# A change to a kernel

A Trainium2 kernel in Tile for eight cores. Each change is traced through the code before it is run; then its result is given, and at the end why.

## The inputs

From the reference program:

~~~python
D_MODEL = 1024
BATCH = 1
SEQ = 512
DEPTH = 2
GRID_W = 64
CTX_LEN = 256
ROPE_THETA = 10000.0
NORM_EPS = 1e-6
SUBLN_EPS = 1e-5
LN_EPS = 1e-5
Q_BLOCK = 128
A_GROUPS = 8
A_WIDTH = D_MODEL // 2
A_GROUP_DIM = A_WIDTH // A_GROUPS
A_CHUNK = 128
B_HEADS = 4
B_HEAD_DIM = 64
B_V_DIM = 2 * B_HEAD_DIM
B_WIDTH = B_HEADS * B_V_DIM
B_QK = B_HEADS * 2 * B_HEAD_DIM
EVEN_IN = 3 * A_WIDTH + 2 * B_QK + 2 * B_WIDTH
EVEN_MIX = A_WIDTH + B_WIDTH
EVEN_SPLITS = (A_WIDTH, 2 * A_WIDTH, 3 * A_WIDTH, 3 * A_WIDTH + B_QK,
               3 * A_WIDTH + 2 * B_QK, 3 * A_WIDTH + 2 * B_QK + B_WIDTH)
C_HEADS = 8
C_NOPE = 128
C_ROPE = 64
C_V = 128
C_Q_RANK = 256
C_KV_RANK = 128
C_WIDTH = C_HEADS * C_V
ODD_IN = C_Q_RANK + C_KV_RANK + C_ROPE + C_WIDTH
ODD_SPLITS = (C_Q_RANK, C_Q_RANK + C_KV_RANK, C_Q_RANK + C_KV_RANK + C_ROPE)
N_EVEN = (DEPTH + 1) // 2
N_ODD = DEPTH // 2
kernel_name = 'hybrid_gmlp_diffattn_mla_prefix_dit'
F32 = jnp.float32
~~~

## The kernel

This version passes the check below. Parts that the changes do not touch are left out, as marked.

~~~python
import math
import numpy as np
import concourse.bass as bass
from concourse import mybir
from concourse.libnrt import PhysicalAddress, get_dma_mask_from_physical, logical_to_physical_core_id
BF = mybir.dt.bfloat16
FH = mybir.dt.float16
F32 = mybir.dt.float32
ACT = mybir.ActivationFunctionType
OP = mybir.AluOpType
AX = mybir.AxisListType
GROUPS = [list(range(8))]
CORES = ("core_a", "core_b", "hbm")
PAIRS = ("core_a", "core_b")
P = 128
LAM_INIT = 0.8 - 0.6 * math.exp(-0.3 * 0)
# ... lines 17 to 27 left out
def _tables():
    dim, gw = 64, 64
    half = dim // 2
# ... lines 31 to 48 left out
    for hf in range(2):
# ... lines 50 to 59 left out
        for hf in range(2):
# ... lines 61 to 73 left out
    sel[0, :64] = 1.0
    sel[1, 64:] = 1.0
# ... lines 76 to 83 stand in the diff
    nc = tc.nc
    hp_np, kr_np, mat_np = _tables()
    c_half = nc.inline_tensor(hp_np, name="c_half")
    c_kr = nc.inline_tensor(kr_np, name="c_kr")
    c_mat = nc.inline_tensor(mat_np, name="c_mat")
    pid = nc.sync.partition_id()
    half = pid % 2
    hb = pid // 2
    E = mybir.EngineType
    def after(dma, inst):
        tc.add_manual_dep(dma.ins, inst.ins.name,
                          mybir.DependencyInfo(mybir.DependencyClass.Sync, mybir.DependencyReason.DATA),
                          reason="paced load")
    from contextlib import ExitStack
    with ExitStack() as st:
        sb = st.enter_context(tc.sbuf_pool(name="sb", bufs=1))
        wk = st.enter_context(tc.sbuf_pool(name="wk", bufs=2))
        pbig = st.enter_context(tc.psum_pool(name="pbig", bufs=2))
        pacc = st.enter_context(tc.psum_pool(name="pacc", bufs=2))
        ptr = st.enter_context(tc.psum_pool(name="ptr", bufs=1))
# ... lines 104 to 107 left out
        def acc(name, shape=(P, 512), dt=F32):
            return pacc.tile(list(shape), dt, name=name, tag="acc")
        turn = [0]
        def trp(name, shape, dt=F32):
            n = int(np.prod(shape[1:])) * mybir.dt.size(dt)
            turn[0] ^= 1
            if turn[0] or n > 1536:
                turn[0] = 1
                return ptr.tile(list(shape), dt, name=name, tag="tr")
            return pts.tile(list(shape), dt, name=name, tag="ts")
        dz = sb.tile([P, P], BF, name="dz")
        def warm(n, out):
            for _ in range(n):
                nc.tensor.matmul(out, dz[:], dz[:], start=True, stop=True)
        def tile(name, shape, dt=F32, tag=None):
            return sb.tile(list(shape), dt, name=name, tag=tag or name)
# ... lines 124 to 136 stand in the diff
        A.dma_start(out=rowsA[0:16, :], in_=ins["norm_w"].rearrange("l (b c) -> (l b) c", c=P))
        A.dma_start(out=rowsA[16:22, :], in_=ins["ada_b"].rearrange("l (b c) -> (l b) c", c=P))
# ... lines 139 to 146 stand in the diff
        W = {}
# ... lines 148 to 162 stand in the diff
        G.memset(ones[:], 1.0)
        hones = tile("hones", [P, P], BF)
# ... lines 165 to 167 left out
        one1 = tile("one1", [1, P])
# ... lines 169 to 171 left out
        sel2 = cm2[0:2, 0:P]
        idb = tile("idb", [P, P], BF)
        G.tensor_copy(idb[:], idh)
        idf = tile("idf", [P, P])
        G.tensor_copy(idf[:], idh)
        def rsqrt_ms(out, ss, n, eps):
# ... lines 178 to 183 stand in the diff
        A.activation(out=cth[:], in_=condf[:], func=ACT.Tanh, scale=0.5)
# ... lines 185 to 190 stand in the diff
            warm(n, pmt[:, 8:136])
            for j in range(3):
# ... lines 193 to 225 stand in the diff
        xA = big("xA", (P, 2, 8, P), FH)
        xB = acc("xB", (P, 8, P), FH)
# ... lines 228 to 234 stand in the diff
                A.activation(out=junk[:], in_=xt[:, t, :], func=ACT.Square, accum_out=ss0[:, t:t + 1])
        def x_h(t):
            xh[t] = wk.tile([P, 1024], FH, name="xh", tag="xh", bufs=3)
            V.tensor_scalar(out=xh[t][:], in0=xt[:, t, :], scalar1=r0[:, t:t + 1], scalar2=None, op0=OP.mult)
# ... lines 239 to 264 stand in the diff
                               in1=vcA[:, 0:8].unsqueeze(2).to_broadcast([P, 8, 2]), op0=OP.add, op1=OP.mult)
        xm = tile("xm", [P, 8, 384], FH)
        kT = [tile("kT0", [P, 384], FH), tile("kT1", [P, 384], FH)]
        qT = tile("qT", [P, 384], FH)
        dk = acc("dk", (P, P))
# ... lines 270 to 276 stand in the diff
            for k in range(8):
                mm(ps, W[seg][:, k, :], xm[:, k, :], start=(k == 0), stop=(k == 7))
        def rope_rest(seg, ps, dst):
            pre = wk.tile([P, 256], FH, name="pre", tag="pre")
            A.copy(pre[:], ps[:, 0:256])
            A.copy(dst[:, 256:384], ps[:, 256:384])
            t1 = wk.tile([P, 256], F32, name="t1", tag="t1")
            V.tensor_tensor(out=t1[:], in0=ps[:, 0:256], in1=cosF, op=OP.mult)
            pr = acc("pr_" + seg, (P, 256))
# ... lines 286 to 293 stand in the diff
        gv = tile("gv", [P, 3, P])
        st_ = tile("st_", [P, 2, 3])
        ps = acc("ps_av", (P, 3, P))
        for t in range(3):
            for k in range(8):
                mm(ps[:, t, :], xm[:, k, t * P:(t + 1) * P], W["av"][:, k, :], start=(k == 0), stop=(k == 7))
        for t in range(3):
# ... lines 301 to 334 stand in the diff
        for f in range(2):
            nc.sync.dma_start(out=xown[48 * f:48 * f + 32, :], in_=xo_l[bass.ds(pid, 1), f, :, :].rearrange("s j d -> (s j) d"))
            nc.sync.dma_start(out=xown[48 * f + 32:48 * f + 48, :], in_=xo_c[bass.ds(pid, 1), f, :, :].rearrange("s j d -> (s j) d"))
        ckr = tile("ckr", [P, 2, 96])
# ... lines 339 to 345 stand in the diff
        sendA = tile("sendA", [P, 8, 48], BF)
        recA = tile("recA", [P, 8, 48], BF)
        recB = tile("recB", [P, 8, 48], BF)
        ev1 = tile("ev1", [P, 8, 3, 2])
        def send_cols(buf, t):
            return buf[:, 4 * t:4 * t + 4, 0:32] if t < 2 else buf[:, :, 32:48]
# ... lines 352 to 384 stand in the diff
            V.reciprocal(rc[:], sm[t][:])
            D = wk.tile([P, 2, P], BF, name="D", tag="D")
            V.tensor_scalar(out=D[:, 0, :], in0=idb[:], scalar1=rc[:, 0:1], scalar2=None, op0=OP.mult)
            V.tensor_scalar(out=D[:, 1, :], in0=idb[:], scalar1=rc[:, 1:2], scalar2=nlam[:], op0=OP.mult, op1=OP.mult)
            D0[t] = D
        pTs = {}
        def at_tr(t):
            pTs[t] = wk.tile([P, 2, 3, P], BF, name="pT", tag="pT")
            hn = 3 if t < 2 else 1
            for hf in range(2):
# ... lines 395 to 405 stand in the diff
            for hf in range(2):
# ... lines 407 to 419 stand in the diff
            nc.tensor.transpose(op_[:], on[:], idh)
            return V.scalar_tensor_tensor(out=send_cols(sendB, t), in0=tok_cols(op_[:], t), scalar=wsub[:],
                                          in1=tok_cols(zg[:, t * P:(t + 1) * P], t), op0=OP.mult, op1=OP.mult)
        def pair_send(cc, sem, dst, src):
            for arm in tc.SwitchCoreId([E.Pool], n=256):
                rank = arm.logical % 8
# ... lines 426 to 466 stand in the diff
        V.tensor_scalar(out=mom[:].rearrange("p a b -> p (a b)"), in0=ssum[:], scalar1=1.0 / 512, scalar2=None, op0=OP.mult)
        var = tile("var", [P, 3])
        V.tensor_tensor(out=var[:], in0=mom[:, 0, :], in1=mom[:, 0, :], op=OP.mult)
        V.tensor_tensor(out=var[:], in0=mom[:, 1, :], in1=var[:], op=OP.subtract)
# ... lines 471 to 550 stand in the diff
        w1v = ins["odd_w_in"][0].rearrange("(k p) c -> p k c", p=P)
        nc.sync.dma_start(out=W1[:], in_=w1v[:, :, 0:448])
        wkv = tile("wkv", [P, 256], BF)
        nc.sync.dma_start(out=wkv[:], in_=ins["c_wkv_b"][0])
        wq = tile("wq", [P, 2, 192], BF)
# ... lines 556 to 559 left out
        m1 = ev1[:].rearrange("p r j c -> p (r j) c")
# ... lines 561 to 568 stand in the diff
        for b in range(8):
# ... lines 570 to 575 stand in the diff
        ms = pts.tile([P, 96], F32, name="ms", tag="ts")
        for q in range(4):
# ... lines 578 to 602 stand in the diff
                            in1=rs[:].unsqueeze(1).to_broadcast([P, 2, 96]), op=OP.mult)
            for k in (2 * q, 2 * q + 1):
# ... lines 605 to 615 stand in the diff
            mm(msd[:, 1, :], hones[:], dsq[:, 1 + k, :], start=(k == 0), stop=(k == 1))
        lnd = tile("lnd", [P, 2, 96])
        A.activation(out=lnd[:], in_=msd[:], func=ACT.Ln, scale=1.0 / 128, bias=eps6[:])
        rd = tile("rd", [P, 2, 96])
        A.activation(out=rd[:], in_=lnd[:], func=ACT.Exp, scale=-0.5)
# ... lines 621 to 623 left out
        V.tensor_tensor(out=k1t[:], in0=krp[:], in1=ckr[:], op=OP.mult)
        V.tensor_tensor(out=skv[:, 1, :], in0=k1t[:, 0, :], in1=k1t[:, 1, :], op=OP.add)
        V.scalar_tensor_tensor(out=skv[:, 0, :], in0=dn[:, 0, :], scalar=vcB[:, 4:5], in1=rd[:, 0, :], op0=OP.mult, op1=OP.mult)
# ... lines 627 to 639 left out
        with tc.collective(replica_groups=GROUPS, shared_outs=[KV[:], CQ[:]], sems=2) as cc:
# ... lines 641 to 652 stand in the diff
        V.tensor_tensor(out=x1z[:], in0=x1[:].rearrange("p k (f j) -> p k f j", f=2)[:, :, :, 0:32],
# ... lines 654 to 659 left out
        for q in range(2):
# ... lines 661 to 666 stand in the diff
        kn = tile("kn", [P, 2, 384], FH)
# ... lines 668 to 674 left out
        ps = acc("ps_qn")
# ... lines 676 to 678 left out
        ps = acc("ps_qr")
        for k in range(2):
            mm(ps[:], wqr[:, k, :], cqT[k], start=(k == 0), stop=(k == 1))
        V.tensor_tensor(out=qr[:], in0=ps[:], in1=tab[:].rearrange("p s u f j -> p (s u f j)"), op=OP.mult)
        isq = (128 + 64) ** -0.5
        V1 = tile("V1", [P, 6, P], BF)
        sO = tile("sO", [P, 8, 64], BF)
        rO = tile("rO", [P, 8, 64], BF)
        S1, e1, sm1 = {}, {}, {}
        def l1_s(t):
            S1[t] = big("S1")
            for j in range(2):
                mm(S1[t][:, j, 0:384], qn[:, t * P:(t + 1) * P], kn[:, j, :], start=True, stop=False)
                mm(S1[t][:, j, 0:384], qr[:, t * P:(t + 1) * P], krT[:, 384 * j:384 * j + 384], start=False, stop=True)
        nm1 = {}
        def l1_max(t):
            nm = wk.tile([P, 1], F32, name="nm", tag="nm", bufs=4)
            V.reduce_max(out=nm[:], in_=S1[t][:, :, 0:384], axis=AX.XY, negate=True)
            nm8 = wk.tile([P, 1], F32, name="nm8", tag="nm8", bufs=4)
            V.tensor_scalar(out=nm8[:], in0=nm[:], scalar1=isq, scalar2=None, op0=OP.mult)
            nm1[t] = nm8
        def l1_exp(t):
            e = wk.tile([P, 2, 384], BF, name="e0", tag="e0")
            sm1[t] = wk.tile([P, 1], F32, name="sm1", tag="sm1")
            A.activation(out=e[:], in_=S1[t][:, :, 0:384], func=ACT.Exp, scale=isq, bias=nm1[t][:], accum_out=sm1[t][:])
            e1[t] = e
        D1, p1 = {}, {}
        def l1_diag(t):
            rc = wk.tile([P, 1], F32, name="rc1", tag="rc1")
# ... lines 708 to 723 stand in the diff
                mm(O[:], V1[:, j, :], p1[t][:, j // 3, j % 3, :], start=(j == 0), stop=(j == 5))
            A.copy(sO[:, 2 * t:2 * t + 2, :].rearrange("p s j -> p (s j)"), O[:])
        fall = tile("fall", [64, 8, 1024], BF, "Wo")
        G.memset(fall[:], 0.0)
        l1_s(0)
# ... lines 729 to 758 stand in the diff
        with tc.collective(replica_groups=GROUPS, shared_outs=[rO[:]], sems=1) as cc:
            (r,) = cc.sems
            inc = cc.remote_dma_broadcast_einops(rO[:], sO[:], remote_sem=r, rearrange="R p S f -> S p R f")
            H2 = [acc("H2a", (P, 4, 64)), acc("H2b", (P, 4, 64))]
            warm(24, H2[0][:].rearrange("p a b -> p (a b)")[:, 0:P])
            cc.wait_inc(r, inc, acquire=[rO[:]])
# ... lines 765 to 789 left out
        A.activation(out=ln2[:], in_=ss2p[:], func=ACT.Ln, scale=1.0 / 1024, bias=eps6[0:64, :])
        r2 = tile("r2", [64, 1])
        A.activation(out=r2[:], in_=ln2[:], func=ACT.Exp, scale=-0.5)
        A.activation(out=fo[:, 0:512], in_=fT[0][0:64, :, :].rearrange("p a b -> p (a b)"), func=ACT.Copy, scale=r2[:])
        V.tensor_scalar(out=fo[:, 512:1024], in0=fT[1][0:64, :, :].rearrange("p a b -> p (a b)"), scalar1=r2[:], scalar2=None, op0=OP.mult)
        ov = outs[0][0].rearrange("(f s j) d -> f j s d", f=2, s=8)
        with tc.collective(replica_groups=GROUPS, shared_outs=[fall[:]], sems=1) as cc:
            (r,) = cc.sems
# ... lines 798 to 800 left out
            for arm in tc.SwitchCoreId([E.Pool], n=256):
                rank = arm.logical % 8
                pa = PhysicalAddress.from_phys(logical_to_physical_core_id(arm.logical - rank, arm.node_id_4), node_id=arm.node_id_4)
                if rank:
                    cc.remote_dma(fall[:, rank, :], fo[:], remote_sem=r, pid=pa.pnc, routing_id=pa.rid,
                                  dma_engine_mask=get_dma_mask_from_physical(arm.pa.phys, pa.phys))
                else:
                    cc.wait_entry_barrier(synchronizes=[fall[:]])
                    cc.wait_inc(r, total, acquire=[fall[:]])
# ... lines 810 to 813 left out
~~~

## The check

Each version is built for the chip and then run in the instruction-level simulator with its race detector on. The run must end, and the outputs must be finite and agree with the reference within bounds. A version can fail by a data race, a semaphore race, a deadlock, NaN or inf, wrong values, a read of memory that it has not written, or a refusal by the build. The simulator fills memory that was never written with NaN and refuses most reads of bytes that still belong to an earlier tile. Tile gives a tile its slot at its first write; tiles of one tag take their slots in the order in which the code first writes them, while other ready work may be reordered; a deadlock over slots is found when the kernel is built. The race detector takes semaphore waits and drains, with what follows from them, as order. Queue order serves between TensorE's matmuls and transposes, except in the row-tile case below; on another engine it does not order a compute instruction's write after an earlier compute instruction's read, whatever the distance. It also counts as data races, when nothing orders them, two engines on one PSUM bank and 32-partition quadrant, reads included; two matmuls from different row tiles of one tiling mode into one bank and quadrant; and two Pool instructions in which different Q7 cores both read or both write the same 16 partitions, the cores being counted from each operand's start partition. A wait on an engine's compute instruction covers its earlier compute instructions. Most reads of SBUF or PSUM bytes last written under another tensor's name are refused, padding included.

## Change 1, to the kernel above

~~~diff
--- before.py
+++ after.py
@@ -76,8 +76,8 @@
     two = np.zeros((P, 2 * P), np.float32)
     for i in range(P):
         d = i % 64
-        two[d, i] = 1.0
-        two[(d + 16 if d % 32 < 16 else d - 16), P + i] = 1.0
+        two[64 + d, i] = 1.0
+        two[64 + (d + 16 if d % 32 < 16 else d - 16), P + i] = 1.0
     mat = np.concatenate([np.eye(P, dtype=np.float32), rot, sel, two], axis=1).astype(np.float16)
     return hp, kr.reshape(8, P, 192), mat
 def kernel(tc, ins, outs):
@@ -124,13 +124,11 @@
         mm = nc.tensor.matmul
         V, A, G = nc.vector, nc.scalar, nc.gpsimd
         nc.gpsimd.memset(dz[:], 0.0)
-        A.preload_act_table_set("gelu_and_others")
+        A.preload_act_table_set("exp_and_others")
         aw = ins["ada_w"]
         cond = tile("cond", [P, 2, 8], BF)
         nc.sync.dma_start(out=cond[:, 0, :], in_=ins["c"][0].rearrange("(p k) -> p k", k=8))
         nc.sync.dma_start(out=cond[:, 1, :], in_=ins["c_ctx"].rearrange("(p k) -> p k", k=8))
-        ada0 = tile("ada0", [P, 8, 384], BF)
-        nc.sync.dma_start(out=ada0[:], in_=aw[0].rearrange("(p k) c -> p k c", k=8))
         cmat = tile("cmat", [P, 2 * P], FH)
         A.dma_start(out=cmat[:], in_=c_mat[:, 0:2 * P])
         rowsA = tile("rowsA", [22, P], BF)
@@ -139,8 +137,12 @@
         xt = tile("xt", [P, 3, 1024], BF, "xt")
         xl_v = ins["x"][0].rearrange("(f t p) d -> p f t d", f=2, p=P)
         xc_v = ins["ctx"][0].rearrange("(f p) d -> p f d", p=P)
-        for t in range(2):
+        def load_x(t):
             nc.sync.dma_start(out=xt[:, t:t + 1, :], in_=xl_v[:, bass.ds(half, 1), t:t + 1, :].rearrange("p f t d -> p (f t) d"))
+        load_x(0)
+        ada0 = tile("ada0", [P, 8, 384], BF)
+        nc.sync.dma_start(out=ada0[:], in_=aw[0].rearrange("(p k) c -> p k c", k=8))
+        load_x(1)
         nc.sync.dma_start(out=xt[:, 2:3, :], in_=xc_v[:, bass.ds(half, 1), :])
         wv = ins["even_w_in"][0].rearrange("(k p) (s h c) -> p k s h c", p=P, s=7, h=4)
         SRC = {"au": 0, "av": 1, "az": 2, "q": 3, "k": 4, "bv": 5, "bz": 6}
@@ -148,15 +150,15 @@
         def load_seg(nm):
             W[nm] = tile("W_" + nm, [P, 8, P], BF)
             return nc.sync.dma_start(out=W[nm][:], in_=wv[:, :, SRC[nm], bass.ds(hb, 1), :].rearrange("p k h c -> p k (h c)"))
-        load_seg("k")
         chalf = tile("chalf", [P, 224])
-        d_half = nc.sync.dma_start(out=chalf[:], in_=c_half[bass.ds(half, 1), :, :].rearrange("a p c -> p (a c)"))
         cm2 = tile("cm2", [P, 3 * P], FH)
         rowsB = tile("rowsB", [13, P], BF)
         aws = tile("aws", [P, 2, P], BF)
         bs2 = tile("bs2", [2, P], BF)
         lnb = tile("lnb", [P, P], BF)
         lv = tile("lv", [1, 4, 64], BF)
+        for i, nm in enumerate(["b_lq1", "b_lk1", "b_lq2", "b_lk2"]):
+            G.dma_start(out=lv[:, i, :], in_=ins[nm][:, :])
         mhalf = tile("mhalf", [P, 4])
         G.memset(mhalf[:], -0.5)
         ones = tile("ones", [P, P], BF)
@@ -178,6 +180,13 @@
             w = ss.shape[-1]
             G.tensor_scalar(out=out, in0=ss, scalar1=1.0 / n, scalar2=eps, op0=OP.mult, op1=OP.add)
             G.tensor_tensor(out=out, in0=out, in1=mhalf[0:ss.shape[0], 0:w], op=OP.pow)
+        lp = tile("lp", [1, 2, 64])
+        G.dma_start(out=rowsB[0:1, :], in_=ins["b_subln_w"][:, :])
+        G.dma_start(out=rowsB[1:2, :], in_=ins["a_ln_w"][:, :])
+        G.dma_start(out=rowsB[2:4, :], in_=ins["c_q_norm_w"][0].rearrange("(b c) -> b c", c=P))
+        G.dma_start(out=rowsB[4:5, :], in_=ins["c_kv_norm_w"][:, :])
+        G.dma_start(out=rowsB[5:13, :], in_=ins["final_w"].rearrange("(b c) -> b c", c=P))
+        G.dma_start(out=bs2[:], in_=ins["a_bs"][0])
         condf = tile("condf", [P, 2, 8])
         V.tensor_copy(condf[:], cond[:])
         cth = tile("cth", [P, 2, 8])
@@ -185,6 +194,15 @@
         V.scalar_tensor_tensor(out=condf[:], in0=cth[:], scalar=1.0, in1=condf[:], op0=OP.add, op1=OP.mult)
         sc = tile("sc", [P, 8, 2], FH)
         V.tensor_scalar(out=sc[:], in0=condf[:].rearrange("p c k -> p k c"), scalar1=0.5, scalar2=None, op0=OP.mult)
+        V.tensor_tensor(out=lp[:], in0=lv[:, 0:4:2, :], in1=lv[:, 1:4:2, :], op=OP.mult)
+        ls = tile("ls", [1, 2])
+        V.reduce_sum(out=ls[:], in_=lp[:], axis=AX.X)
+        le = tile("le", [1, 2])
+        A.activation(out=le[:], in_=ls[:], func=ACT.Exp)
+        A.preload_act_table_set("gelu_and_others")
+        nlam1 = tile("nlam1", [1, 1])
+        V.tensor_tensor(out=nlam1[:], in0=le[:, 1:2], in1=le[:, 0:1], op=OP.subtract)
+        V.tensor_scalar(out=nlam1[:], in0=nlam1[:], scalar1=-LAM_INIT, scalar2=None, op0=OP.add)
         def ada_mm(w, layer, n=0):
             pmt = trp("pm%d" % layer, (P, 136))
             pm = pmt[:, 0:6].rearrange("p (a b) -> p a b", a=3)
@@ -193,33 +211,20 @@
                 for k in range(8):
                     mm(pm[:, j, :], w[:, k, j * P:(j + 1) * P], sc[:, k, :], start=(k == 0), stop=(k == 7))
             return pm
+        nlam = tile("nlam", [P, 1])
         def ada_mine(pm, layer):
             mine = tile("mine%d" % layer, [P, 3, 2])
             i = V.tensor_tensor(out=mine[:], in0=pm,
                                 in1=vcA[:, 16 + 3 * layer:19 + 3 * layer].unsqueeze(2).to_broadcast([P, 3, 2]), op=OP.add)
             return mine, i
-        pm0 = ada_mm(ada0, 0, 40)
         vr = trp("vrA", (P, 22), BF)
         nc.tensor.transpose(vr[:], rowsA[:], idb[0:22, 0:22])
         vcA = tile("vcA", [P, 22])
         V.tensor_copy(vcA[:], vr[:])
-        mine0, gate0 = ada_mine(pm0, 0)
+        lps = acc("lps", (P, 1))
+        mm(lps[:], one1[:], nlam1[:], start=True, stop=True)
+        V.tensor_copy(nlam[:], lps[:])
         ev0 = tile("ev0", [P, 8, 3, 2])
-        d = load_seg("q")
-        after(d, gate0)
-        load_seg("av")
-        load_seg("au")
-        nc.sync.dma_start(out=cm2[:], in_=c_mat[:, 2 * P:5 * P])
-        nc.sync.dma_start(out=rowsB[0:1, :], in_=ins["b_subln_w"][:, :])
-        nc.sync.dma_start(out=rowsB[1:2, :], in_=ins["a_ln_w"][:, :])
-        nc.sync.dma_start(out=rowsB[2:4, :], in_=ins["c_q_norm_w"][0].rearrange("(b c) -> b c", c=P))
-        nc.sync.dma_start(out=rowsB[4:5, :], in_=ins["c_kv_norm_w"][:, :])
-        nc.sync.dma_start(out=rowsB[5:13, :], in_=ins["final_w"].rearrange("(b c) -> b c", c=P))
-        for i, nm in enumerate(["b_lq1", "b_lk1", "b_lq2", "b_lk2"]):
-            nc.sync.dma_start(out=lv[:, i, :], in_=ins[nm][:, :])
-        nc.sync.dma_start(out=aws[:], in_=ins["a_ws"][0].rearrange("g p q -> p g q"))
-        nc.sync.dma_start(out=bs2[:], in_=ins["a_bs"][0])
-        nc.sync.dma_start(out=lnb[:], in_=ins["a_ln_b"][:, :].to_broadcast([P, P]))
         ss0 = tile("ss0", [P, 3])
         r0 = tile("r0", [P, 3])
         xh = {}
@@ -228,7 +233,7 @@
         xp = {0: xA[:, 0], 1: xA[:, 1], 2: xB[:]}
         def x_sq(t):
             junk = wk.tile([P, 1024], BF, name="junk", tag="junk")
-            if t == 1:
+            if t == 2:
                 V.scalar_tensor_tensor(out=junk[:], in0=xt[:, t, :], scalar=1.0, in1=xt[:, t, :], op0=OP.mult, op1=OP.mult,
                                        accum_out=ss0[:, t:t + 1])
             else:
@@ -239,26 +244,40 @@
         def x_tr(t):
             for k in range(8):
                 nc.tensor.transpose(xp[t][:, k, :], xh[t][:, k * P:(k + 1) * P], idh)
-        for t in range(3):
-            x_sq(t)
+        x_sq(0)
+        rsqrt_ms(r0[:, 0:1], ss0[:, 0:1], 1024.0, 1e-6)
+        x_h(0)
+        x_tr(0)
+        kps = trp("ps_k", (P, 384))
+        pm0 = ada_mm(ada0, 0)
+        mine0, gate0 = ada_mine(pm0, 0)
+        x_sq(1)
+        x_sq(2)
         with tc.collective(replica_groups=GROUPS, shared_outs=[ev0[:]], sems=1) as cc:
             (r,) = cc.sems
             inc = cc.remote_dma_broadcast_einops(ev0[:], mine0[:], remote_sem=r, repeat="R p j c -> S p R j c")
-            for t in range(3):
+            for t in (1, 2):
                 rsqrt_ms(r0[:, t:t + 1], ss0[:, t:t + 1], 1024.0, 1e-6)
-            cosT = tile("cosT", [P, 4, 64])
-            sinT = tile("sinT", [P, 4, 64])
-            for i, tb in enumerate([cosT, sinT]):
-                G.tensor_tensor(out=tb[:], in0=chalf[:, 72 * i:72 * i + 4].unsqueeze(2).to_broadcast([P, 4, 64]),
-                                in1=chalf[:, 72 * i + 8:72 * i + 72].unsqueeze(1).to_broadcast([P, 4, 64]), op=OP.mult)
             cc.wait_inc(r, inc, acquire=[ev0[:]])
+        cosT = tile("cosT", [P, 4, 64])
+        sinT = tile("sinT", [P, 4, 64])
+        for i, tb in enumerate([cosT, sinT]):
+            G.tensor_tensor(out=tb[:], in0=chalf[:, 72 * i:72 * i + 4].unsqueeze(2).to_broadcast([P, 4, 64]),
+                            in1=chalf[:, 72 * i + 8:72 * i + 72].unsqueeze(1).to_broadcast([P, 4, 64]), op=OP.mult)
+        d = load_seg("k")
+        after(d, gate0)
+        nc.sync.dma_start(out=chalf[:], in_=c_half[bass.ds(half, 1), :, :].rearrange("a p c -> p (a c)"))
+        load_seg("q")
+        load_seg("av")
+        load_seg("au")
+        nc.sync.dma_start(out=cm2[:], in_=c_mat[:, 2 * P:5 * P])
+        nc.sync.dma_start(out=aws[:], in_=ins["a_ws"][0].rearrange("g p q -> p g q"))
+        nc.sync.dma_start(out=lnb[:], in_=ins["a_ln_b"][:, :].to_broadcast([P, P]))
         m0 = ev0[:].rearrange("p r j c -> p (r j) c")
         cosF = cosT[:].rearrange("p a b -> p (a b)")
         sinF = sinT[:].rearrange("p a b -> p (a b)")
-        kps = trp("ps_k", (P, 384))
-        for t in range(3):
+        for t in (1, 2):
             x_h(t)
-            warm(12, kps[:, 0:P])
             x_tr(t)
         s0 = tile("s0", [P, 8, 2])
         V.scalar_tensor_tensor(out=s0[:], in0=m0[:, 8:16, :], scalar=1.0,
@@ -270,7 +289,12 @@
         for k in range(8):
             V.tensor_scalar(out=xm[:, k, 0:256].rearrange("p (a b) -> p a b", a=2), in0=xA[:, :, k, :],
                             scalar1=s0[:, k, 0:1], scalar2=m0[:, k, 0:1], op0=OP.mult, op1=OP.add)
-            A.activation(out=xm[:, k, 256:384], in_=xB[:, k, :], func=ACT.Identity, scale=s0[:, k, 1:2], bias=m0[:, k, 1:2])
+        for k in range(8):
+            if k < 6:
+                A.activation(out=xm[:, k, 256:384], in_=xB[:, k, :], func=ACT.Identity, scale=s0[:, k, 1:2], bias=m0[:, k, 1:2])
+            else:
+                V.tensor_scalar(out=xm[:, k, 256:384], in0=xB[:, k, :], scalar1=s0[:, k, 1:2], scalar2=m0[:, k, 1:2],
+                                op0=OP.mult, op1=OP.add)
             warm(2, dk[:])
             mm(kps[:], W["k"][:, k, :], xm[:, k, :], start=(k == 0), stop=(k == 7))
         def proj(ps, seg):
@@ -286,8 +310,15 @@
             mm(pr[:], roth, pre[:], start=True, stop=True)
             t2 = wk.tile([P, 256], F32, name="t2", tag="t2")
             V.tensor_tensor(out=t2[:], in0=pr[:], in1=sinF, op=OP.mult)
-            V.tensor_tensor(out=dst[:, 0:256], in0=t1[:], in1=t2[:], op=OP.add)
-        rope_rest("k", kps, kT[0][:])
+            return V.tensor_tensor(out=dst[:, 0:256], in0=t1[:], in1=t2[:], op=OP.add)
+        gate_k = rope_rest("k", kps, kT[0][:])
+        d = load_seg("bv")
+        after(d, gate_k)
+        ada1 = tile("ada1", [P, 8, 384], BF)
+        for i in range(2):
+            nc.sync.dma_start(out=ada1[:, 4 * i:4 * i + 4, :], in_=aw[1].rearrange("(p k) c -> p k c", k=8)[:, 4 * i:4 * i + 4, :])
+        load_seg("az")
+        load_seg("bz")
         qps = trp("ps_q", (P, 384))
         proj(qps[:], "q")
         rope_rest("q", qps, qT[:])
@@ -301,34 +332,9 @@
             A.activation(out=gv[:, t, :], in_=ps[:, t, :], func=ACT.Gelu, accum_out=st_[:, 0, t:t + 1])
         for t in range(3):
             j2 = wk.tile([P, P], F32, name="j2", tag="j2")
-            stat_gate = A.activation(out=j2[:], in_=gv[:, t, :], func=ACT.Square, accum_out=st_[:, 1, t:t + 1])
+            V.scalar_tensor_tensor(out=j2[:], in0=gv[:, t, :], scalar=1.0, in1=gv[:, t, :], op0=OP.mult, op1=OP.mult,
+                                   accum_out=st_[:, 1, t:t + 1])
         stall = tile("stall", [P, 8, 6])
-        load_seg("bv")
-        ps_au = trp("ps_au", (P, 384))
-        proj(ps_au[:], "au")
-        gu = tile("gu", [P, 384])
-        A.activation(out=gu[:], in_=ps_au[:], func=ACT.Gelu)
-        A.preload_act_table_set("exp_and_others")
-        vr = trp("vrB", (P, 13), BF)
-        nc.tensor.transpose(vr[:], rowsB[:], idb[0:13, 0:13])
-        vcB = tile("vcB", [P, 13])
-        V.tensor_copy(vcB[:], vr[:])
-        wsT = tile("wsT", [P, 2, P], BF)
-        tp = acc("wstp", (P, 2, P), BF)
-        for g in range(2):
-            nc.tensor.transpose(tp[:, g, :], aws[:, g, :], idb[:])
-        V.tensor_copy(wsT[:], tp[:])
-        cps = acc("cps", (P, P))
-        for g in range(2):
-            mm(cps[64 * g:64 * g + 64, :], lnb[:, 64 * g:64 * g + 64], wsT[:, g, :], start=True, stop=False)
-            mm(cps[64 * g:64 * g + 64, :], sel2[:, 64 * g:64 * g + 64], bs2[:], start=False, stop=True)
-        Cm = tile("Cm", [P, P])
-        V.tensor_scalar(out=Cm[:], in0=cps[:], scalar1=0.5, scalar2=None, op0=OP.mult)
-        d = load_seg("az")
-        after(d, stat_gate)
-        load_seg("bz")
-        ada1 = tile("ada1", [P, 8, 384], BF)
-        nc.sync.dma_start(out=ada1[:], in_=aw[1].rearrange("(p k) c -> p k c", k=8))
         xown = tile("xown", [96, 1024], BF)
         xo_l = ins["x"][0].rearrange("(f s j) d -> s f j d", f=2, s=8)
         xo_c = ins["ctx"][0].rearrange("(f s j) d -> s f j d", f=2, s=8)
@@ -339,7 +345,7 @@
         nc.sync.dma_start(out=ckr[:].rearrange("p a b -> p (a b)"), in_=c_kr[bass.ds(pid, 1), :, :].rearrange("s p c -> p (s c)"))
         Wo = tile("Wo", [P, 8, 1024], BF, "Wo")
         wov = ins["even_w_out"][0].rearrange("(k p) c -> p k c", p=P)
-        for i in range(2):
+        for i in range(3):
             nc.sync.dma_start(out=Wo[:, 2 * i:2 * i + 2, :], in_=wov[:, 2 * i:2 * i + 2, :])
         Vt = [tile("Vt0", [P, 3, P], FH), tile("Vt1", [P, 3, P], FH)]
         sendB = tile("sendB", [P, 8, 48], BF)
@@ -352,33 +358,30 @@
         def tok_cols(ap, t):
             return ap.rearrange("p (s j) -> p s j", j=32 if t < 2 else 16)
         sm, es, S0, Ot = {}, {}, {}, {}
-        def at_s(t, hfs=(0, 1)):
+        def at_s(t, hfs=(0, 1), ms_=(0, 1)):
             if t not in S0:
                 S0[t] = [big("S"), big("S")]
-            for hf in hfs:
-                for m in range(2):
+            for m in ms_:
+                for hf in hfs:
                     ql = qT[64 * m:64 * m + 64, t * P:(t + 1) * P]
                     lo, hi = (0, 384) if t < 2 else (256, 384)
                     mm(S0[t][m][:, hf, 0:hi - lo], ql, kT[hf][64 * m:64 * m + 64, lo:hi], start=True, stop=True)
         nm8s = {}
-        def at_max(t):
+        def at_max(t, m):
             n = 384 if t < 2 else 128
-            nm8s[t] = []
-            for m in range(2):
-                nm = wk.tile([P, 1], F32, name="nm", tag="nm", bufs=4)
-                V.reduce_max(out=nm[:], in_=S0[t][m][:, :, 0:n], axis=AX.XY, negate=True)
-                nm8 = wk.tile([P, 1], F32, name="nm8", tag="nm8", bufs=4)
-                V.tensor_scalar(out=nm8[:], in0=nm[:], scalar1=0.125, scalar2=None, op0=OP.mult)
-                nm8s[t].append(nm8)
-        def at_exp(t):
+            nm = wk.tile([P, 1], F32, name="nm", tag="nm", bufs=4)
+            V.reduce_max(out=nm[:], in_=S0[t][m][:, :, 0:n], axis=AX.XY, negate=True)
+            nm8 = wk.tile([P, 1], F32, name="nm8", tag="nm8", bufs=4)
+            V.tensor_scalar(out=nm8[:], in0=nm[:], scalar1=0.125, scalar2=None, op0=OP.mult)
+            nm8s[t, m] = nm8
+        def at_exp(t, m):
             n = 384 if t < 2 else 128
-            sm[t] = wk.tile([P, 2], F32, name="sm", tag="sm")
-            es[t] = []
-            for m in range(2):
-                e = wk.tile([P, 2, 384], BF, name="e%d" % m, tag="e%d" % m)
-                A.activation(out=e[:, :, 0:n], in_=S0[t][m][:, :, 0:n], func=ACT.Exp, scale=0.125, bias=nm8s[t][m][:],
-                             accum_out=sm[t][:, m:m + 1])
-                es[t].append(e)
+            if m == 0:
+                sm[t] = wk.tile([P, 2], F32, name="sm", tag="sm")
+            e = wk.tile([P, 2, 384], BF, name="e%d" % m, tag="e%d" % m)
+            A.activation(out=e[:, :, 0:n], in_=S0[t][m][:, :, 0:n], func=ACT.Exp, scale=0.125, bias=nm8s[t, m][:],
+                         accum_out=sm[t][:, m:m + 1])
+            es[t, m] = e
         D0 = {}
         def at_diag(t):
             rc = wk.tile([P, 2], F32, name="rc", tag="rc")
@@ -395,11 +398,8 @@
                 tp = acc("pTp", (P, 3, P))
                 for i in range(hn):
                     for m in range(2):
-                        mm(tp[:, i, :], es[t][m][:, hf, i * P:(i + 1) * P], D0[t][:, m, :], start=(m == 0), stop=(m == 1))
-                if hf == 0:
-                    A.copy(pTs[t][:, 0, 0:hn, :], tp[:, 0:hn, :])
-                else:
-                    V.tensor_copy(pTs[t][:, 1, 0:hn, :], tp[:, 0:hn, :])
+                        mm(tp[:, i, :], es[t, m][:, hf, i * P:(i + 1) * P], D0[t][:, m, :], start=(m == 0), stop=(m == 1))
+                A.copy(pTs[t][:, hf, 0:hn, :], tp[:, 0:hn, :])
         def at_o(t):
             O = trp("O", (P, P))
             n = 3 if t < 2 else 1
@@ -407,13 +407,19 @@
                 for i in range(n):
                     mm(O[:], pTs[t][:, hf, i, :], Vt[hf][:, i if t < 2 else 2, :], start=(hf == 0 and i == 0), stop=(hf == 1 and i == n - 1))
             Ot[t] = O
-        def at_post(t):
-            O = Ot[t]
-            so = wk.tile([P, 1], F32, name="so", tag="so")
-            j2 = wk.tile([P, P], F32, name="j2", tag="j2")
-            A.activation(out=j2[:], in_=O[:], func=ACT.Square, accum_out=so[:])
-            ro = wk.tile([P, 1], F32, name="ro", tag="ro")
-            rsqrt_ms(ro[:], so[:], 128.0, 1e-5)
+        post = {}
+        def at_post(t, hold=None):
+            if hold is not False:
+                O = Ot[t]
+                so = wk.tile([P, 1], F32, name="so", tag="so")
+                j2 = wk.tile([P, P], F32, name="j2", tag="j2")
+                A.activation(out=j2[:], in_=O[:], func=ACT.Square, accum_out=so[:])
+                ro = wk.tile([P, 1], F32, name="ro", tag="ro")
+                rsqrt_ms(ro[:], so[:], 128.0, 1e-5)
+                post[t] = (O, ro)
+                if hold:
+                    return None
+            O, ro = post[t]
             on = wk.tile([P, P], FH, name="on", tag="on")
             V.tensor_scalar(out=on[:], in0=O[:], scalar1=ro[:], scalar2=None, op0=OP.mult)
             op_ = acc("onT", (P, P), FH)
@@ -426,41 +432,62 @@
                 pa = PhysicalAddress.from_phys(logical_to_physical_core_id(arm.logical - rank + (rank ^ 1), arm.node_id_4), node_id=arm.node_id_4)
                 cc.remote_dma(dst, src, remote_sem=sem, pid=pa.pnc, routing_id=pa.rid,
                               dma_engine_mask=get_dma_mask_from_physical(arm.pa.phys, pa.phys))
-        lp = tile("lp", [1, 2, 64])
         with tc.collective(replica_groups=GROUPS, shared_outs=[kT[1][:], Vt[1][:], stall[:]], sems=3) as cc:
             rk, rv, r = cc.sems
             pair_send(cc, rk, kT[1][:], kT[0][:])
-            G.tensor_tensor(out=lp[:], in0=lv[:, 0:4:2, :], in1=lv[:, 1:4:2, :], op=OP.mult)
+            at_s(0, hfs=(0,))
+            ps_au = trp("ps_au", (P, 384))
+            proj(ps_au[:], "au")
+            gu = tile("gu", [P, 384])
+            A.activation(out=gu[:], in_=ps_au[:], func=ACT.Gelu)
+            A.preload_act_table_set("exp_and_others")
             inc = cc.remote_dma_broadcast_einops(stall[:], st_[:].rearrange("p a b -> p (a b)"), remote_sem=r, repeat="R p f -> S p R f")
+            cc.wait_inc(rk, 16, acquire=[kT[1][:]])
+            at_s(0, hfs=(1,))
+            at_max(0, 0)
+            at_exp(0, 0)
+            at_max(0, 1)
+            at_exp(0, 1)
             ps_v = trp("ps_v", (P, 3, P))
             for t in range(3):
                 for k in range(8):
                     mm(ps_v[:, t, :], xm[:, k, t * P:(t + 1) * P], W["bv"][:, k, :], start=(k == 0), stop=(k == 7))
             V.tensor_copy(Vt[0][:], ps_v[:])
-            cc.wait_inc(rk, 16, acquire=[kT[1][:]])
             pair_send(cc, rv, Vt[1][:], Vt[0][:])
-            at_s(0)
-            at_max(0)
-            ls = tile("ls", [1, 2])
-            V.reduce_sum(out=ls[:], in_=lp[:], axis=AX.X)
-            le = tile("le", [1, 2])
-            A.activation(out=le[:], in_=ls[:], func=ACT.Exp)
-            at_exp(0)
-            nlam1 = tile("nlam1", [1, 1])
-            V.tensor_tensor(out=nlam1[:], in0=le[:, 1:2], in1=le[:, 0:1], op=OP.subtract)
-            V.tensor_scalar(out=nlam1[:], in0=nlam1[:], scalar1=-LAM_INIT, scalar2=None, op0=OP.add)
-            lps = acc("lps", (P, 1))
-            mm(lps[:], one1[:], nlam1[:], start=True, stop=True)
-            nlam = tile("nlam", [P, 1])
-            V.tensor_copy(nlam[:], lps[:])
+            at_s(1)
+            vr = trp("vrB", (P, 13), BF)
+            nc.tensor.transpose(vr[:], rowsB[:], idb[0:13, 0:13])
+            wsT = tile("wsT", [P, 2, P], BF)
+            tp = acc("wstp", (P, 2, P), BF)
+            for g in range(2):
+                nc.tensor.transpose(tp[:, g, :], aws[:, g, :], idb[:])
+            vcB = tile("vcB", [P, 13])
+            V.tensor_copy(vcB[:], vr[:])
+            V.tensor_copy(wsT[:], tp[:])
+            at_diag(0)
             cc.wait_inc(r, inc, acquire=[stall[:]])
             cc.wait_inc(rv, 16, acquire=[Vt[1][:]])
+        at_tr(0)
+        at_max(1, 0)
+        at_exp(1, 0)
+        at_max(1, 1)
+        at_exp(1, 1)
+        ps = trp("ps_az", (P, 384))
+        proj(ps[:], "az")
+        tz = wk.tile([P, 384], F32, name="tz", tag="tz")
+        A.activation(out=tz[:], in_=ps[:], func=ACT.Tanh, scale=0.5)
+        uz = tile("uz", [P, 384])
+        V.scalar_tensor_tensor(out=uz[:], in0=tz[:], scalar=1.0, in1=ps[:], op0=OP.add, op1=OP.mult)
+        G.tensor_tensor(out=uz[:], in0=uz[:], in1=gu[:], op=OP.mult)
+        at_s(2)
+        at_o(0)
+        at_diag(1)
         wsub = tile("wsub", [P, 1])
         G.tensor_scalar(out=wsub[:], in0=vcB[:, 0:1], scalar1=0.5 * (1.0 - LAM_INIT), scalar2=None, op0=OP.mult)
         wln = tile("wln", [P, 1])
         G.tensor_scalar(out=wln[:], in0=vcB[:, 1:2], scalar1=0.5, scalar2=None, op0=OP.mult)
         smk = tile("smk", [P, 8, 6])
-        V.tensor_tensor(out=smk[:], in0=stall[:], in1=chalf[:, 216:224].unsqueeze(2).to_broadcast([P, 8, 6]), op=OP.mult)
+        G.tensor_tensor(out=smk[:], in0=stall[:], in1=chalf[:, 216:224].unsqueeze(2).to_broadcast([P, 8, 6]), op=OP.mult)
         ssum = tile("ssum", [P, 6])
         V.reduce_sum(out=ssum[:], in_=smk[:].rearrange("p r s -> p s r"), axis=AX.X)
         mom = tile("mom", [P, 2, 3])
@@ -471,80 +498,67 @@
         V.tensor_scalar(out=var[:], in0=var[:], scalar1=0.0, scalar2=None, op0=OP.max)
         rln = tile("rln", [P, 3])
         rsqrt_ms(rln[:], var[:], 1.0, 1e-5)
-        at_s(1)
-        at_diag(0)
-        at_max(1)
-        at_tr(0)
-        at_exp(1)
-        ps = trp("ps_az", (P, 384))
-        proj(ps[:], "az")
-        tz = wk.tile([P, 384], F32, name="tz", tag="tz")
-        A.activation(out=tz[:], in_=ps[:], func=ACT.Tanh, scale=0.5)
-        uz = tile("uz", [P, 384])
-        V.scalar_tensor_tensor(out=uz[:], in0=tz[:], scalar=1.0, in1=ps[:], op0=OP.add, op1=OP.mult)
-        G.tensor_tensor(out=uz[:], in0=uz[:], in1=gu[:], op=OP.mult)
-        at_s(2)
-        at_o(0)
-        at_max(2)
-        at_diag(1)
         at_tr(1)
-        at_exp(2)
+        at_max(2, 0)
+        at_exp(2, 0)
+        at_max(2, 1)
+        at_exp(2, 1)
+        pm1 = ada_mm(ada1, 1)
+        mine1, _ = ada_mine(pm1, 1)
         ps = trp("ps_bz", (P, 384))
         proj(ps[:], "bz")
         tz = wk.tile([P, 384], F32, name="tz", tag="tz")
         A.activation(out=tz[:], in_=ps[:], func=ACT.Tanh, scale=0.5)
         zg = tile("zg", [P, 384])
         V.scalar_tensor_tensor(out=zg[:], in0=tz[:], scalar=1.0, in1=ps[:], op0=OP.add, op1=OP.mult)
-        at_post(0)
-        at_o(1)
-        vn = tile("vn", [P, 3, P], FH)
-        for t in range(3):
-            V.tensor_scalar(out=vn[:, t, :], in0=gv[:, t, :], scalar1=mom[:, 0, t:t + 1], scalar2=rln[:, t:t + 1],
-                            op0=OP.subtract, op1=OP.mult)
-        mx = acc("mx", (P, 3, P))
-        for g in range(2):
-            for t in range(3):
-                mm(mx[64 * g:64 * g + 64, t, :], vn[:, t, 64 * g:64 * g + 64], wsT[:, g, :], start=True, stop=True)
-        at_diag(2)
-        ta = tile("ta", [P, 3, P])
-        V.scalar_tensor_tensor(out=ta[:], in0=mx[:], scalar=wln[:], in1=Cm[:].unsqueeze(1).to_broadcast([P, 3, P]),
-                               op0=OP.mult, op1=OP.add)
-        for t in range(3):
-            gate_a = V.tensor_tensor(out=send_cols(sendA, t), in0=tok_cols(ta[:, t, :], t), in1=tok_cols(uz[:, t * P:(t + 1) * P], t), op=OP.mult)
-        at_tr(2)
-        at_o(2)
-        at_post(1)
-        pm1 = ada_mm(ada1, 1)
-        mine1, _ = ada_mine(pm1, 1)
         with tc.collective(replica_groups=GROUPS, shared_outs=[recA[:], recB[:], ev1[:]], sems=3) as cc:
             ra, rb, rm = cc.sems
+            im = cc.remote_dma_broadcast_einops(ev1[:], mine1[:], remote_sem=rm, repeat="R p j c -> S p R j c")
+            at_diag(2)
+            at_post(0)
+            at_o(1)
+            vn = tile("vn", [P, 3, P], FH)
+            for t in range(3):
+                G.tensor_scalar(out=vn[:, t, :], in0=gv[:, t, :], scalar1=mom[:, 0, t:t + 1], scalar2=rln[:, t:t + 1],
+                                op0=OP.subtract, op1=OP.mult)
+            at_tr(2)
+            cps = acc("cps", (P, P))
+            for g in range(2):
+                mm(cps[64 * g:64 * g + 64, :], lnb[:, 64 * g:64 * g + 64], wsT[:, g, :], start=True, stop=False)
+                mm(cps[64 * g:64 * g + 64, :], sel2[:, 64 * g:64 * g + 64], bs2[:], start=False, stop=True)
+            Cm = tile("Cm", [P, P])
+            A.activation(out=Cm[:], in_=cps[:], func=ACT.Copy, scale=0.5)
+            at_post(1)
+            at_o(2)
+            mx = acc("mx", (P, 3, P))
+            for g in range(2):
+                for t in range(3):
+                    mm(mx[64 * g:64 * g + 64, t, :], vn[:, t, 64 * g:64 * g + 64], wsT[:, g, :], start=True, stop=True)
+            ta = tile("ta", [P, 3, P])
+            V.scalar_tensor_tensor(out=ta[:], in0=mx[:], scalar=wln[:], in1=Cm[:].unsqueeze(1).to_broadcast([P, 3, P]),
+                                   op0=OP.mult, op1=OP.add)
+            at_post(2, hold=True)
+            for t in range(3):
+                gate_a = V.tensor_tensor(out=send_cols(sendA, t), in0=tok_cols(ta[:, t, :], t), in1=tok_cols(uz[:, t * P:(t + 1) * P], t), op=OP.mult)
             ia = cc.remote_dma_broadcast_einops(recA[:], sendA[:], remote_sem=ra, rearrange="R p S f -> S p R f")
-            gate_b = at_post(2)
+            gate_b = at_post(2, hold=False)
             ib = cc.remote_dma_broadcast_einops(recB[:], sendB[:], remote_sem=rb, rearrange="R p S f -> S p R f")
-            im = cc.remote_dma_broadcast_einops(ev1[:], mine1[:], remote_sem=rm, repeat="R p j c -> S p R j c")
             xop = trp("xop", (P, 8, 96), BF)
             for k in range(8):
                 nc.tensor.transpose(xop[:, k, :], xown[:, k * P:(k + 1) * P], idb[0:96, 0:96])
             xoT = tile("xoT", [P, 8, 96], BF)
             A.copy(xoT[:], xop[:])
             A.preload_act_table_set("natural_log_exp_and_others")
-            def expand(name, src, n, dt=F32, eng=G):
+            def expand(name, src, dt=F32, eng=G):
                 t = tile(name, [P, 8, 2, 48], dt)
                 for f in range(2):
                     eng.tensor_copy(t[:, :, f, 0:32], src[:, :, 0:1].to_broadcast([P, 8, 32]))
                     eng.tensor_copy(t[:, :, f, 32:48], src[:, :, 1:2].to_broadcast([P, 8, 16]))
                 return t[:].rearrange("p k f j -> p k (f j)")
-            g0e = expand("g0e", m0[:, 16:24, :], 96)
-            tab = tile("tab", [P, 4, 2, 2, 32])
-            for f in range(2):
-                for u in range(2):
-                    G.tensor_tensor(out=tab[:, :, u, f, :], in0=chalf[:, 144 + 4 * f:148 + 4 * f].unsqueeze(2).to_broadcast([P, 4, 32]),
-                                    in1=chalf[:, 152 + 32 * u:184 + 32 * u].unsqueeze(1).to_broadcast([P, 4, 32]), op=OP.mult)
+            cc.wait_inc(rm, im, acquire=[ev1[:]])
+            g0e = expand("g0e", m0[:, 16:24, :], eng=V)
             cc.wait_inc(ra, ia, acquire=[recA[:]])
             cc.wait_inc(rb, ib, acquire=[recB[:]])
-            cc.wait_inc(rm, im, acquire=[ev1[:]])
-        d = nc.sync.dma_start(out=Wo[:, 4:6, :], in_=wov[:, 4:6, :])
-        after(d, gate_a)
         d = nc.sync.dma_start(out=Wo[:, 6:8, :], in_=wov[:, 6:8, :])
         after(d, gate_b)
         W1 = tile("W1", [P, 8, 448], BF)
@@ -561,8 +575,8 @@
         s1 = tile("s1", [P, 8, 2])
         V.scalar_tensor_tensor(out=s1[:], in0=m1[:, 8:16, :], scalar=1.0,
                                in1=vcA[:, 8:16].unsqueeze(2).to_broadcast([P, 8, 2]), op0=OP.add, op1=OP.mult)
-        s1e = expand("s1e", s1[:], 96, eng=V)
-        t1h = expand("t1h", m1[:, 0:8, :], 96, FH, eng=V)
+        s1e = expand("s1e", s1[:], eng=V)
+        t1h = expand("t1h", m1[:, 0:8, :], FH, eng=V)
         Hq = [acc("H0", (P, 2, 96)), acc("H1", (P, 2, 96)), big("H2", (P, 2, 96)), big("H3", (P, 2, 96))]
         rA = recA[:].rearrange("p (h f) j -> p h (f j)", f=2)
         rB = recB[:].rearrange("p (h f) j -> p h (f j)", f=2)
@@ -570,6 +584,8 @@
             for h in range(4):
                 mm(Hq[b // 2][:, b % 2, :], Wo[:, h, b * P:(b + 1) * P], rA[:, h, :], start=(b % 2 == 0 and h == 0), stop=False,
                    skip_group_check=True)
+        dn = ptr.tile([P, 4, 96], F32, name="dn", tag="tr")
+        warm(24, dn[:].rearrange("p a b -> p (a b)")[:, 0:P])
         h1 = tile("h1", [P, 8, 96])
         h1s = tile("h1s", [P, 8, 96])
         hsq = tile("hsq", [P, 8, 96], BF)
@@ -578,25 +594,35 @@
             for b in (2 * q, 2 * q + 1):
                 for h in range(4):
                     mm(Hq[q][:, b % 2, :], Wo[:, 4 + h, b * P:(b + 1) * P], rB[:, h, :], start=False, stop=(h == 3), skip_group_check=True)
+        def down(k, mv, first, last):
+            for i, (w, n) in enumerate([(W1[:, k, 256:384], P), (W1[:, k, 0:128], P), (W1[:, k, 128:256], P), (W1[:, k, 320:448], P)]):
+                mm(dn[0:n, i, :], w, mv, start=(first and i == 0), stop=last, skip_group_check=True)
+        for k in range(8):
+            down(k, t1h[:, k, :], k == 0, False)
         for q in range(4):
             sl = slice(2 * q, 2 * q + 2)
             V.tensor_tensor(out=h1[:, sl, :], in0=Hq[q][:], in1=g0e[:, sl, :], op=OP.mult)
-            V.tensor_tensor(out=h1[:, sl, :], in0=h1[:, sl, :], in1=xoT[:, sl, :], op=OP.add)
+            (G if q < 2 else V).tensor_tensor(out=h1[:, sl, :], in0=h1[:, sl, :], in1=xoT[:, sl, :], op=OP.add)
             A.activation(out=hsq[:, sl, :], in_=h1[:, sl, :], func=ACT.Square)
             for bb in (2 * q, 2 * q + 1):
                 mm(ms[:], ones[:], hsq[:, bb, :], start=(bb == 0), stop=(bb == 7))
+        tab = tile("tab", [P, 4, 2, 2, 32])
+        for f in range(2):
+            for u in range(2):
+                G.tensor_tensor(out=tab[:, :, u, f, :], in0=chalf[:, 144 + 4 * f:148 + 4 * f].unsqueeze(2).to_broadcast([P, 4, 32]),
+                                in1=chalf[:, 152 + 32 * u:184 + 32 * u].unsqueeze(1).to_broadcast([P, 4, 32]), op=OP.mult)
+        wqr = tile("wqr", [P, 2, P], BF)
+        G.tensor_copy(wqr[:, :, 0:64], wq[:, :, 128:192])
+        wsrc = wq[:, :, 128:192].rearrange("p k (s a b) -> p k s a b", s=2, a=2)
+        wdst = wqr[:, :, 64:128].rearrange("p k (s a b) -> p k s a b", s=2, a=2)
+        for a in range(2):
+            G.tensor_copy(wdst[:, :, :, a, :], wsrc[:, :, :, 1 - a, :])
         for q in range(2):
             V.tensor_tensor(out=h1s[:, 4 * q:4 * q + 4, :], in0=h1[:, 4 * q:4 * q + 4, :], in1=s1e[:, 4 * q:4 * q + 4, :], op=OP.mult)
         lnv = tile("lnv", [P, 96])
         A.activation(out=lnv[:], in_=ms[:], func=ACT.Ln, scale=1.0 / 1024, bias=eps6[:])
         rs = tile("rs", [P, 96])
         A.activation(out=rs[:], in_=lnv[:], func=ACT.Exp, scale=-0.5)
-        dn = ptr.tile([P, 4, 96], F32, name="dn", tag="tr")
-        def down(k, mv, first, last):
-            for i, (w, n) in enumerate([(W1[:, k, 256:384], P), (W1[:, k, 0:128], P), (W1[:, k, 128:256], P), (W1[:, k, 384:448], 64)]):
-                mm(dn[0:n, i, :], w, mv, start=(first and i == 0), stop=last, skip_group_check=True)
-        for k in range(8):
-            down(k, t1h[:, k, :], k == 0, False)
         x1 = tile("x1", [P, 8, 96], FH)
         for q in range(4):
             V.tensor_tensor(out=x1[:, 2 * q:2 * q + 2, :], in0=h1s[:, 2 * q:2 * q + 2, :],
@@ -605,11 +631,11 @@
                 down(k, x1[:, k, :], False, k == 7)
         dsq = tile("dsq", [P, 3, 96], BF)
         A.activation(out=dsq[:], in_=dn[:, 0:3, :], func=ACT.Square)
-        krh = tile("krh", [64, 96], FH)
-        V.tensor_copy(krh[:], dn[0:64, 3, :])
+        krh = tile("krh", [P, 96], FH)
+        V.tensor_copy(krh[:], dn[:, 3, :])
         krp = acc("krp", (P, 2, 96))
         for d_ in range(2):
-            mm(krp[:, d_, :], cm2[0:64, P + P * d_:2 * P + P * d_], krh[:], start=True, stop=True)
+            mm(krp[:, d_, :], cm2[:, P + P * d_:2 * P + P * d_], krh[:], start=True, stop=True)
         msd = pts.tile([P, 2, 96], F32, name="msd", tag="ts")
         mm(msd[:, 0, :], ones[:], dsq[:, 0, :], start=True, stop=True)
         for k in range(2):
@@ -641,12 +667,6 @@
             ra, rb = cc.sems
             inc = cc.remote_dma_broadcast_einops(KV[:], skv[:], remote_sem=ra, repeat="R p a c -> S p a R c")
             inc2 = cc.remote_dma_broadcast_einops(CQ[:], sq[:].rearrange("p a f j -> p a (f j)"), remote_sem=rb, repeat="R p a c -> S p a R c")
-            wqr = tile("wqr", [P, 2, P], BF)
-            V.tensor_copy(wqr[:, :, 0:64], wq[:, :, 128:192])
-            wsrc = wq[:, :, 128:192].rearrange("p k (s a b) -> p k s a b", s=2, a=2)
-            wdst = wqr[:, :, 64:128].rearrange("p k (s a b) -> p k s a b", s=2, a=2)
-            for a in range(2):
-                V.tensor_copy(wdst[:, :, :, a, :], wsrc[:, :, :, 1 - a, :])
             cc.wait_inc(ra, inc, acquire=[KV[:]])
             cc.wait_inc(rb, inc2, acquire=[CQ[:]])
         x1z = tile("x1z", [P, 8, 2, 32], FH)
@@ -661,6 +681,8 @@
             tz1 = wk.tile([P, 4, 64], F32, name="tz1", tag="tz1")
             A.activation(out=tz1[:], in_=Z[q][:], func=ACT.Tanh, scale=0.5)
             V.scalar_tensor_tensor(out=zs[:, 4 * q:4 * q + 4, :], in0=tz1[:], scalar=1.0, in1=Z[q][:], op0=OP.add, op1=OP.mult)
+        fall = tile("fall", [64, 8, 1024], BF, "Wo")
+        G.memset(fall[:], 0.0)
         ckvT = KV[:, 0, :, :].rearrange("p r c -> p (r c)")
         krT = KV[:, 1, :, :].rearrange("p r c -> p (r c)")
         cqT = [CQ[:, k, :, :].rearrange("p r c -> p (r c)") for k in range(2)]
@@ -708,16 +730,16 @@
             V.reciprocal(rc[:], sm1[t][:])
             D1[t] = wk.tile([P, P], FH, name="D1", tag="D1")
             V.tensor_scalar(out=D1[t][:], in0=idh, scalar1=rc[:], scalar2=None, op0=OP.mult)
+        tps = {}
         def l1_tr(t):
+            for hf in range(2):
+                tps[hf] = acc("pTp", (P, 3, P))
+                for i in range(3):
+                    mm(tps[hf][:, i, :], e1[t][:, hf, i * P:(i + 1) * P], D1[t][:], start=True, stop=True)
+        def l1_ev(t):
             p1[t] = wk.tile([P, 2, 3, P], BF, name="pT", tag="pT")
-            for hf in range(2):
-                tp = acc("pTp", (P, 3, P))
-                for i in range(3):
-                    mm(tp[:, i, :], e1[t][:, hf, i * P:(i + 1) * P], D1[t][:], start=True, stop=True)
-                if hf == 0:
-                    A.copy(p1[t][:, 0], tp[:])
-                else:
-                    V.tensor_copy(p1[t][:, 1], tp[:])
+            A.copy(p1[t][:, 0], tps[0][:])
+            V.tensor_copy(p1[t][:, 1], tps[1][:])
         def l1_o(t):
             O = trp("O1", (P, P))
             for j in range(6):
@@ -729,30 +751,35 @@
         l1_s(1)
         l1_max(0)
         l1_exp(0)
+        vp = [acc("vp", (P, 3, P)), acc("vp", (P, 3, P))]
         for q in range(2):
-            vp = acc("vp", (P, 3, P))
             for j in range(3):
-                mm(vp[:, j, :], ckvT[:, (3 * q + j) * P:(3 * q + j + 1) * P], wkv[:, P:2 * P], start=True, stop=True)
-            A.copy(V1[:, 3 * q:3 * q + 3, :], vp[:])
+                mm(vp[q][:, j, :], ckvT[:, (3 * q + j) * P:(3 * q + j + 1) * P], wkv[:, P:2 * P], start=True, stop=True)
         l1_max(1)
+        A.copy(V1[:, 0:3, :], vp[0][:])
         l1_exp(1)
+        V.tensor_copy(V1[:, 3:6, :], vp[1][:])
         l1_s(2)
         l1_diag(0)
         l1_tr(0)
         l1_max(2)
+        l1_s(3)
+        l1_ev(0)
+        l1_exp(2)
         l1_o(0)
-        l1_s(3)
-        l1_exp(2)
         l1_diag(1)
         l1_tr(1)
         l1_max(3)
+        l1_ev(1)
+        l1_exp(3)
         l1_o(1)
-        l1_exp(3)
         l1_diag(2)
         l1_tr(2)
+        l1_ev(2)
         l1_o(2)
         l1_diag(3)
         l1_tr(3)
+        l1_ev(3)
         l1_o(3)
         A.preload_act_table_set("natural_log_exp_and_others")
         fo = tile("fo", [64, 1024], BF)
~~~

### Trace

1. Hunks in order.
- `two` moves to rows 64 to 127.
- The act-table preload, the `ada0` load and the `xt` loads are reordered.
- `load_seg("k")` and the `d_half` load of `chalf` are removed. `lv`, `rowsB` and `bs2` now load from the Pool queue.
- The lambda chain (`lp`, `ls`, `le`, `nlam1`, `nlam`) moves early. `pm0` and `mine0` come after `vcA`.
- x tile 0 is normalised and transposed before the first collective. `cosT`/`sinT` move after it, followed by the loads of `W["k"]`, `chalf`, `q`, `av`, `au`, `cm2`, `aws` and `lnb`.
- `bv`, `ada1`, `az` and `bz` load after the k rope. `Wo` loads three pieces there instead of two.
- Attention is split per `m`, and `at_post` can be held. Work moves into and between the collectives, and the order of the `trp` and `acc` tiles changes.
- `dn` is taken earlier, its fourth part is 128 wide, and `krh` is [128, 96].
- `wqr` moves to Pool, and `tab`, already on Pool, moves later. A `fall` tile is added. Layer 1 is split into `l1_tr` and `l1_ev`.

2. `two`, `down` and `krh`. The fourth weight is now `W1[:, k, 320:448]`, so the rope columns 384..447 land on partitions 64..127 of `dn[:, 3, :]`. Row `64 + d` of `two` picks them up, and rows 0..63 of `two` are zero. `cm2` holds matrix columns 256..639, which are `sel` and then `two`, and `cm2[:, P + P*d_ : ...]` reads `two` on all 128 rows. Partitions 0..63 of `krh` carry finite values against zero weights. The index change is consistent.

3. `lv` and the lambda chain. `G.dma_start(out=lv[:, i, :], ...)` for i = 0..3 stands before `V.tensor_tensor(out=lp[:], in0=lv[:, 0:4:2, :], ...)`. `nlam1` is formed before `mm(lps[:], one1[:], nlam1[:])`, and the definition of `one1` stands earlier; its fill is in left-out lines. `exp_and_others` is preloaded for `Exp`, and Tanh is in that set by the Trainium skill's ScalarE page. That chain closes.

4. `vcA` and `mine0`. `ada_mine` reads `vcA[:, 16:19]`. Its call now follows `V.tensor_copy(vcA[:], vr[:])`. `gate0` exists before `after(d, gate0)`. Closed.

5. `chalf`: who writes it before its first reader? The old writer was `d_half = nc.sync.dma_start(out=chalf[:], in_=c_half[...])`, right behind `chalf = tile("chalf", [P, 224])`. The hunk deletes it and leaves only the tile call, which writes nothing. The next mention in the changed code is the `cosT`/`sinT` loop.
- Trip i = 0 reads `chalf[:, 0:4]` and `chalf[:, 8:72]` into `cosT`.
- Trip i = 1 reads `chalf[:, 72:76]` and `chalf[:, 80:144]` into `sinT`.
- Only after the loop come `d = load_seg("k")`, `after(d, gate0)` and then `nc.sync.dma_start(out=chalf[:], ...)`.

Could another line have filled those bytes? No printed line between the tile call and the loop writes `chalf`, and the tag "chalf" belongs to this tile alone.

6. Could the load be scheduled ahead of the loop? Tile tracks dependencies in the order in which the code issues accesses. Here the read comes first and the write second, so the DMA is a write after a read and must follow both Pool instructions. The tracking therefore fixes the wrong order. `after(d, gate0)` concerns only `W["k"]`. The Pool instructions read 136 columns that nothing has written, on every schedule and on every core.

7. What would those bytes do? They would be the NaN fill. `cosF` and `sinF` would carry NaN into `t1`, `t2`, `kT` and the scores. The offending read comes before any of that, at the first `G.tensor_tensor`. The later readers of `chalf`, `smk` and `tab`, follow the DMA and are sound. The tile also has no slot from a first write when the loop reads it.

8. The other moved loads. `W["k"]` is first read by `mm(kps[:], W["k"]...)`, after `load_seg("k")`. `cm2`, `aws` and `lnb` are read well after their loads, and `rowsB` before the `vrB` transpose. `ada1` is loaded in two halves covering k = 0..7 before `ada_mm(ada1, 1)`. `Wo` pieces 0..2 cover 0..5, and the fourth covers 6:8. Only `chalf` has its reader first.

9. `trp` slots. By the printed calls, `turn` gives `vrA` tr, `kps` ts, `pm0` tr, `ps_q` ts, `ps_au` tr, `ps_v` ts, `vrB` tr, `ps_az` ts, `O(0)` tr, `pm1` ts, `ps_bz` tr. Thus `ps_bz` needs the slot of `O(0)`, whose last readers are in `at_post(0)`, issued after `ps_bz`. Are those readers dependent on `ps_bz`? The Square into `j2` and the product into `on` use only `O`, `ro` and their own tiles. `zg` enters only in the later `scalar_tensor_tensor`. Ready work may be reordered, so this is no forced cycle from the tags alone. Whether opening the collective fences that reordering is not printed, so a slot deadlock remains a lesser possibility.

10. `fall` is now made both before `ckvT` and, in untouched lines, before `l1_s(0)`. Both use tag "Wo". The first has only its memset, so it frees the single slot for the second. That is redundant but harmless.

11. `dn` and `warm(24, dn...)`. The warm matmuls write columns 0..127 of `dn`. `down(0, ..., first=True)` then starts with `start=True` at i = 0, which clears the bits of that bank over all four quadrants (PSUM page of the Trainium skill). The parts i = 1..3 then overwrite. Closed.

12. Weighing. The read of `chalf` ahead of its only write is certain on every schedule and early in the run. NaN is its consequence. The `O(0)`/`ps_bz` slot order is only possible. The forecast is a refused read of never-written bytes at the `cosT` multiply.

Verdict before the run: it reads memory that it has not written, or goes out of bounds (chance of passing: 3 in 100).

### Result

The version deadlocked.

~~~text
concourse.bass_interp.DeadlockException: Deadlock detected!
Tile ps_bz_1158 (needed by I-1159, InstMatmult from kernel.py::302) is waiting for a slot of tag 'tr' of pool 'ptr' (bufs=1); all of that tag's slots are held by O_1072.
If the tiles on a line above must be live at the same time, raise bufs= for their tag or give some of them another tag.
Core 0, ins I-1160, InstMatmult from kernel.py::302 deadlocked waiting for instruction I-1159, InstMatmult from kernel.py::302 to start in instruction I-1160
Core 0, ins I-1161, InstMatmult from kernel.py::302 deadlocked waiting for instruction I-1160, InstMatmult from kernel.py::302 to start in instruction I-1161
Core 0, ins I-1168, InstActivation from kernel.py::511 deadlocked waiting for instruction I-1166, InstMatmult from kernel.py::302 to complete in instruction I-1168
Core 0, ins I-1170, InstTensorScalarPtr from kernel.py::513 deadlocked waiting for instruction I-1168, InstActivation from kernel.py::511 to complete in instruction I-1170
Core 0, ins I-1175, InstReciprocal from kernel.py::388 deadlocked waiting for instruction I-1170, InstTensor
~~~

## Why change 1 failed

Another version passed the same check. Against the failing version (the hunks that bear on the fault; 2 others are left out):

~~~diff
--- before.py
+++ after.py
@@ -204,7 +204,7 @@
         V.tensor_tensor(out=nlam1[:], in0=le[:, 1:2], in1=le[:, 0:1], op=OP.subtract)
         V.tensor_scalar(out=nlam1[:], in0=nlam1[:], scalar1=-LAM_INIT, scalar2=None, op0=OP.add)
         def ada_mm(w, layer, n=0):
-            pmt = trp("pm%d" % layer, (P, 136))
+            pmt = trp("pm%d" % layer, (P, 136)) if layer == 0 else acc("pm1", (P, 136))
             pm = pmt[:, 0:6].rearrange("p (a b) -> p a b", a=3)
             warm(n, pmt[:, 8:136])
             for j in range(3):
~~~

The message gives the rule: `ps_bz` needs the one slot of tag 'tr' in pool `ptr` (bufs=1), and `O_1072` holds it. `trp` alternates through `turn[0] ^= 1`, and no tile here exceeds 1536 bytes. The calls give `vrA` tr, `kps` ts, `pm0` tr, `ps_q` ts, `ps_au` tr, `ps_v` ts, `vrB` tr, `ps_az` ts, `O` of `at_o(0)` tr, `pm1` ts, `ps_bz` tr. The only readers of that `O`, the Square and the `on` product, stand in `at_post(0)`, which the code issues after `ps_bz`, its Tanh and `zg`. The message shows the queue behind them: I-1160 and I-1161 behind I-1159, activation I-1168 behind I-1166, I-1170 behind it, then a reciprocal, I-1175, which by its number after `zg` is that of `at_diag(2)`; it shares no data with I-1170 and still waits for it. The Square and the `on` product are issued later still, on the same two engines, and the message reports `O_1072` still holding the slot.

In the passing kernel `at_post(0)` also followed `ps_bz`, but no `pm1` came between: `O` fell on tr and `ps_bz` on ts. Moving `ada_mm(ada1, 1)` there flipped the parity.

The repair's `acc("pm1", (P, 136))` for layer 1 takes `pm1` out of the alternation, so `ps_bz` gets ts, freed by `ps_az`, whose readers come earlier. That cures the cycle.

On a chip. The build stops while the instructions are being ordered, so no program exists and nothing reaches a chip.

The trace in hindsight. Step 9 had the right count, "`O(0)` tr, `pm1` ts, `ps_bz` tr", and named the late readers in `at_post(0)`. It then held that "this is no forced cycle from the tags alone" and left the deadlock "a lesser possibility", assuming the Square could overtake I-1168 because it shares no data with it. The check promises only that ready work may be reordered. The printed code has the Tanh and `zg` ahead of the Square and `on` product on their engines, with the slot's next owner before its holder's last reader; that deserved first rank.

Step 12 ranked by certainty in the run and overlooked that a slot deadlock is found when the kernel is built, before any read is simulated. The `chalf` reading in steps 5 and 6 follows from the printed lines: the loop precedes the only load. Its outcome was not run, because the build stopped first. The passing version does not have that fault.

To carry over. When a change adds or moves a call to an allocator that alternates between tags, recount the tag of every later tile and check, for a tag with one slot, that the holder's last reader is issued before the next tile's first write. Rank a build-time slot cycle ahead of any fault of the run.
